# A change to a kernel

A Trainium2 kernel in raw Bass. Each change is traced through the code before it is run; then its result is given, and at the end why.

## The inputs

From the reference program:

~~~python
D_MODEL = 1024
BATCH = 1
SEQ = 128
DEPTH = 2
DEC_BATCH = 1
DEC_SEQ = 512
PAST_LEN = 128
GRID_W = 64
HEAD_DIM = 64
MLA_HEADS = 6
MLA_Q_LORA = 256
MLA_KV_LORA = 128
MLA_NOPE = 64
MLA_ROPE = 32
MLA_V = 64
NA_HEADS = 4
NA_WIN_ROWS = 8
NA_WIN_COLS = 16
GQA_HEADS = 6
GQA_KV_HEADS = 2
MIX_W = MLA_HEADS * MLA_V + NA_HEADS * HEAD_DIM + GQA_HEADS * HEAD_DIM
D_FF = -(-8 * D_MODEL // (3 * 256)) * 256
ROPE_THETA = 10000.0
Q_BLOCK = 128
EPS = 1e-6
NEG_INF = -1e30
OFF_CKV = MLA_Q_LORA
OFF_KROPE = OFF_CKV + MLA_KV_LORA
OFF_NA = OFF_KROPE + MLA_ROPE
OFF_GQA = OFF_NA + 3 * NA_HEADS * HEAD_DIM
OFF_GK = OFF_GQA + GQA_HEADS * HEAD_DIM
OFF_GV = OFF_GK + GQA_KV_HEADS * HEAD_DIM
IN_COLS = OFF_GV + GQA_KV_HEADS * HEAD_DIM
kernel_name = 'hybrid_mla_natten_gqa_diffusion_step'
~~~

The reference program's inputs, by name, type and shape:

~~~text
x_prompt: float32 [1, 128, 1024]
x_sample: float32 [1, 512, 1024]
cache_mla_ckv: float32 [1, 2, 128, 128]
cache_mla_krope: float32 [1, 2, 128, 32]
cache_na_k: float32 [1, 2, 128, 4, 64]
cache_na_v: float32 [1, 2, 128, 4, 64]
cache_gqa_k: float32 [1, 2, 128, 2, 64]
cache_gqa_v: float32 [1, 2, 128, 2, 64]
c: float32 [1, 1024]
c_ctx: float32 [1024]
w_ada: float32 [2, 1024, 6144]
b_ada: float32 [2, 6144]
norm_mix_g: float32 [2, 1024]
norm_ffn_g: float32 [2, 1024]
w_in: float32 [2, 1024, 1824]
mla_q_norm_g: float32 [2, 256]
mla_kv_norm_g: float32 [2, 128]
w_q_up: float32 [2, 256, 576]
w_kv_up: float32 [2, 128, 768]
na_rpb: float32 [2, 4, 15, 31]
gqa_q_norm_g: float32 [2, 64]
gqa_k_norm_g: float32 [2, 64]
w_out: float32 [2, 1024, 1024]
w_gate: float32 [2, 1024, 2816]
w_up: float32 [2, 1024, 2816]
w_down: float32 [2, 2816, 1024]
final_norm_g: float32 [1024]
~~~

## The kernel

This version passes the check below. Parts that the changes do not touch are left out, as marked.

~~~python
from contextlib import ExitStack
import concourse.bass as bass
from concourse import mybir
F32 = mybir.dt.float32
F32R = mybir.dt.float32r
ALU = mybir.AluOpType
ACT = mybir.ActivationFunctionType
AX = mybir.AxisListType
P = 128
DM = 1024
KD = DM // P
LAT, CTX, T = 512, 128, 640
HALF = T // 2
NT = T // P
DEPTH = 2
EPS = 1e-6
GRID_W, ROWS = 64, 8
OFF_CKV, OFF_KR, OFF_NA = 256, 384, 416
NA_Q, NA_K, NA_V = OFF_NA, OFF_NA + 256, OFF_NA + 512
OFF_G = OFF_NA + 768
G_K = OFF_G + 384
G_V = OFF_G + 512
IN_COLS = G_V + 128
IC = 8
ICW = IN_COLS // IC
QW = 576
FB = 2816 // 256
NADA = 48
ADA1 = 16
RING1, RING2, RING3 = 9, 4, 7
FIRST = list(range(ADA1))
REST = list(range(ADA1, NADA))
REST_AT = [0, 0, 5, 10, 15, 20, 24, 28, 32]
AHEAD = [list(range(NADA * b // (FB - 1), NADA * (b + 1) // (FB - 1))) for b in range(FB - 1)] + [[]]
HF_DVE = (0, 4, 7)
NORM_BANK = [5, 3, 5, 3, 5]
KEYS = 768
WIN = 713
MLA_SCALE = 96.0 ** -0.5
HD_SCALE = 0.125
HEADS = [("na", h) for h in range(4)] + [("mla", h) for h in range(6)] + [("gqa", h) for h in range(6)]
PAIR_TILE = [3, 4, 0, 1, 2, 5, 6, 7]
NH = len(HEADS)
NP = NH // 2
UNITS = 5 * NH
TS = 5 * NH + NP
NA_M = [(0, 1), (0, 2), (1, 3), (2, 3)]
NA_OFF = [0, 256, 640, 1024]
NA_COLS = 1280
def na_range(m):
    if m == 4:
        return 0, 3
    ns = [n for n in range(4) if NA_M[n][0] <= m <= NA_M[n][1]]
    return ns[0], ns[-1]
def normaliser(g):
    na = HEADS[g][0] == "na"
    return {"pool": (0, 4) if na else (0, 1, 4), "act": (1, 2) if na else (2,), "dve": (3,)}
def normalised(engine, g):
    return sum(len(normaliser(h)[engine]) for h in range(g))
def key_slot(g):
    kind, h = HEADS[g]
    return (h // 3, h % 3 == 0) if kind == "gqa" else (g % 2, True)
def prep_steps(g):
    kind, h = HEADS[g]
    if kind == "mla":
        s = [("Qa", g), ("Qb", g), ("Ka", g), ("Kb", g)]
        if h < 2:
            s.append(("Kpe", g))
        return s
    return [("Ka", g), ("Qa", g), ("Qb", g)] if key_slot(g)[1] else [("Qa", g), ("Qb", g)]
def schedule():
    def prep(g):
        steps = [("BM", g)] if g < NH and HEADS[g][0] == "na" else []
        if g < NH:
            steps += [("C", g)] + [("M",) + s for s in prep_steps(g)]
        if g >= 1 and g % 2 == 1:
            steps += [("M", "Va", g - 1), ("M", "Vb", g - 1)] if HEADS[g - 1][0] == "mla" else [("V", g - 1)]
        return steps
    slots = 5 * NH + 7
    extra = [[] for _ in range(2 * slots)]
    def spread(steps, first, count, leave=()):
        places = [i for i in range(2 * count) if i not in leave]
        for n, st in enumerate(steps):
            extra[2 * first + places[n * len(places) // len(steps)]].append(st)
# ... lines 85 to 90 left out
    order = [("BM", 0)]
# ... lines 92 to 112 left out
SCHED = schedule()
HEAD0 = [("M",) + s for s in prep_steps(0)]
MISC = [s[1:] for s in HEAD0 + SCHED if s[0] == "M"]
MISC_AT = {s: n for n, s in enumerate(MISC)}
NM = len(MISC)
T_AT = {s: n for n, s in enumerate([s for s in SCHED if s[0] in ("T", "TP")])}
S_AT = {s: n for n, s in enumerate([s for s in SCHED if s[0] == "S"])}
NV = 5
def kind_of_pair(pair):
    return HEADS[2 * pair][0]
def v_at(pair):
    return pair if pair < 2 else pair - 3
def last_t_of(g):
    return T_AT[("T", g, 4)]
def build(nc, a, out):
    ctx = ExitStack()
    with ctx:
        def sem(name):
            return ctx.enter_context(nc.semaphore(name))
        def sb(name, shape, dt=F32, scope=ctx):
            return scope.enter_context(nc.sbuf_tensor(name, shape, dt))
        x = sb("x", [P, KD, T])
        ada_w = sb("ada_w", [P, 2, DM])
        mod = sb("mod", [P, DEPTH, NADA, 2])
# ... lines 137 to 141 left out
        warm = sb("warm", [P, 1])
        b_ada = sb("b_ada", [P, DEPTH, NADA])
        norm_g = sb("norm_g", [P, DEPTH, 2, KD])
        fin_g = sb("fin_g", [P, KD])
# ... lines 146 to 160 left out
        rsum = sb("rsum", [P, UNITS])
        rinv = sb("rinv", [P, UNITS])
        s1 = ExitStack()
        bias_h = sb("bias_h", [P, 2, NA_COLS], F32, s1)
        win = sb("win", [P, WIN + 7], F32, s1)
        sb("pad_h", [P, 10 * T - 2 * NA_COLS - WIN - 7], F32, s1)
        ckvT = sb("ckvT", [P, 2, KEYS], F32R, s1)
        wkv = sb("wkv", [P, 2, KEYS], F32R, s1)
        s1.close()
        hT = sb("hT", [P, KD, 2, T], F32R)
        s2 = ExitStack()
        tn = sb("tn", [P, 2, T], F32, s2)
        hf = sb("hf", [P, 2, T], F32, s2)
        sq = sb("sq", [P, 2, T], F32, s2)
        ada_w1 = sb("ada_w1", [P, RING1 - RING2, DM], F32, s2)
        sb("pad_z", [P, NT * IN_COLS - 6 * T - (RING1 - RING2) * DM], F32, s2)
        ada_wq = sb("ada_wq", [P, RING2 - 2, DM], F32, s2)
        s2.close()
        s3 = ExitStack()
        act = sb("act", [P, 2, 2, T], F32R, s3)
        sl = sb("sl", [P, 2, HALF], F32, s3)
# ... lines 182 to 184 left out
        dw_raw = sb("dw_raw", [P, 2, DM], F32, s3)
        s3.close()
        s8 = ExitStack()
        sb("pad_wo", [P, 2 * 2 * T + 2 * 2 * HALF], F32, s8)
        ada_wf = sb("ada_wf", [P, RING3 - 2, DM], F32, s8)
        junk_f = sb("junk_f", [P, 2, DM], mybir.dt.bfloat16, s8)
        s8.close()
        z = sb("z", [P, NT, IN_COLS])
        qm = sb("qm", [P, NT, QW])
        sb("z_end", [P, 32])
        s4 = ExitStack()
        wi_raw = sb("wi_raw", [P, 2, KD, ICW], F32, s4)
        wi = sb("wi", [P, 2, 2, KD, ICW], F32R, s4)
        s6 = ExitStack()
        silu_c = sb("silu_c", [P, 2, DM], F32, s6)
        s6.close()
        cqT = sb("cqT", [P, 2, 2, T], F32R, s4)
        wq_raw = sb("wq_raw", [P, 2, QW], F32, s4)
        wq = sb("wq", [P, 2, 2, QW], F32R, s4)
        s4.close()
        s5 = ExitStack()
        gw_raw = sb("gw_raw", [P, 2, KD, 256], F32, s5)
        gw = sb("gw", [P, 2, 2, KD, 256], F32R, s5)
        dw = sb("dw", [P, 2, 2, DM], F32R, s5)
        silu_f = sb("silu_f", [P, 2, DM], F32, s5)
        s5.close()
        V = sb("V", [P, 2, 2, 6, 192], F32R)
        K = sb("K", [P, 2, 2, KEYS], F32R)
        Q = sb("Q", [P, 2, 2, T], F32R)
        pT = sb("pT", [P, 2, 2, 512], F32R)
        probs = sb("probs", [P, 2, 4, T])
        probs_p = sb("probs_p", [P, 4, P])
        ztmp = sb("ztmp", [P, 512])
        wkv_raw = sb("wkv_raw", [P, KEYS])
        ps = ctx.enter_context(nc.psum_tensor("ps", [P, 8, 512], F32))
        const_in = sem("const_in")
        x_in = sem("x_in")
        small_in = sem("small_in")
        ones_set = sem("ones_set")
        cond_in = sem("cond_in")
        silu_done = sem("silu_done")
        ada_in = [sem(f"ada_in{i}") for i in range(RING1)]
        ada_done = sem("ada_done")
        coef_done = sem("coef_done")
        sq_ready = sem("sq_ready")
        acc_dve = sem("acc_dve")
        acc_pool = sem("acc_pool")
        sq_summed = sem("sq_summed")
        ss_done = sem("ss_done")
        rms_ready = sem("rms_ready")
# ... lines 235 to 308 left out
        dots = sem("dots")
# ... lines 310 to 316 left out
        XD = KD + FB * KD
        def settled(eng, passed):
            eng.sem_inc(passed, 1)
        block = ctx.enter_context(nc.Block())
        def v_slots(pair, q, t0, n):
            v = V[:, pair % 2, q, t0:t0 + n, :]
            return bass.AP(tensor=v.tensor, offset=v.offset, ap=[list(v.ap[0]), [192, n], [128, 2], [1, 64]])
        def v_sources(g, q):
            kind, h = HEADS[g]
            pair = g // 2
            res = []
            for slot in range(2):
                c0 = NA_V + 64 * (h + slot) if kind == "na" else G_V + 64 * ((h + slot) // 3)
                cc = 64 * (h + slot) if kind == "na" else 64 * ((h + slot) // 3)
                cache = vc_na if kind == "na" else vc_g
                d0 = 128 * slot
                res.append((V[:, pair % 2, q, 0:NT, d0:d0 + 64], z[:, 0:NT, c0:c0 + 64], V[:, pair % 2, 0, 0:NT, d0:d0 + 64]))
                res.append((V[:, pair % 2, q, 5, d0:d0 + 64], cache[:, cc:cc + 64], V[:, pair % 2, 0, 5, d0:d0 + 64]))
            return res
        def ring_of(l, t):
            if l:
                return RING3, t
            return (RING1, t) if t < ADA1 else (RING2, t - ADA1)
        def ada_slot(l, t):
            ring, n = ring_of(l, t)
            slot = n % ring
            if slot < 2:
                where = ada_w[:, slot]
            elif l:
                where = ada_wf[:, slot - 2]
            elif slot < RING2:
                where = ada_wq[:, slot - 2]
            else:
                where = ada_w1[:, slot - RING2]
            return where, ada_in[slot], 16 * (len(slot_users(l, t)) + 1), l * NADA + t
        def slot_users(l, t):
            slot = ring_of(l, t)[1] % ring_of(l, t)[0]
            tiles = [(m, u) for m in range(l + 1) for u in range(t if m == l else NADA)]
            return [(m, u) for m, u in tiles if ring_of(m, u)[1] % ring_of(m, u)[0] == slot]
        def in_flight(u, lag):
            return ([u - lag] if u >= lag else []) + (list(range(UNITS - lag, UNITS)) if u == UNITS - 1 else [])
        def reciprocals(ve, l, u):
            for w in in_flight(u, 2):
                ve.wait_ge(exp_done, l * UNITS + w + 1)
                ve.reciprocal(rinv[:, w:w + 1], rsum[:, w:w + 1]).then_inc(rinv_ready, 1)
                norm_unit(ve, "dve", l, w)
        def norm_unit(eng, who, l, u):
# ... lines 364 to 380 left out
                settled(eng, passed_po)
                eng.tensor_scalar(t, t, rinv[:, u:u + 1], None, ALU.mult).then_inc(p_ready, 1)
        @block.sync
        def _(sp):
            def ada_load(l, t):
                dst, arrived, _, _ = ada_slot(l, t)
                before = slot_users(l, t)
                if before:
                    m, u = before[-1]
                    sp.wait_ge(dots, 2 * (m * NADA + u + 1))
                sp.dma_start(dst, a["w_adaT"][l, t * P:(t + 1) * P, :]).then_inc(arrived, 16)
            def wi_load(l, c):
                if c >= 2:
                    sp.wait_ge(wi_ready, l * IC + c - 1)
                sp.dma_start(wi_raw[:, c % 2], a["w_in"][l, :, c * ICW:(c + 1) * ICW]
                             .rearrange("(k p) n -> p k n", p=P)).then_inc(wi_in[c % 2], 16)
            for l in range(DEPTH):
                if l == 0:
                    sp.dma_start(silu_c[:], a["cond"].unsqueeze(0).broadcast_to([P, 2, DM])).then_inc(cond_in, 16)
                    for t in FIRST:
                        ada_load(l, t)
                        if t == 12:
                            wi_load(l, 0)
                else:
                    sp.wait_ge(gate_ready, 2 * l * FB)
                    sp.wait_ge(up_ready, 2 * l * FB)
                    wi_load(l, 0)
                    sp.wait_ge(x_done, l * XD + 1)
                wi_load(l, 1)
                sp.dma_start(kv_g[:], a["kv_g"][l:l + 1, :].to_broadcast([P, P])).then_inc(small_in, 16)
                sp.dma_start(g8[:], a["g8"][l:l + 1, :].to_broadcast([P, 512])).then_inc(small_in, 16)
# ... lines 412 to 441 left out
                for o in range(KD):
# ... lines 443 to 446 left out
                    if o == 1:
# ... lines 448 to 451 left out
                        if l + 1 < DEPTH:
                            sp.dma_start(silu_f[:], a["cond"].unsqueeze(0).broadcast_to([P, 2, DM])).then_inc(cond_in, 16)
                if l + 1 < DEPTH:
                    sp.wait_ge(y_ps, l * XD + KD)
# ... lines 456 to 474 left out
        def _(pe):
            def split_mm(dst, lh, ll, rh, rl, start, stop):
                pe.matmul(dst, lh, rh, start=start, stop=False, skip_group_check=True)
                pe.matmul(dst, lh, rl, start=False, stop=False, skip_group_check=True)
                return pe.matmul(dst, ll, rh, start=False, stop=stop, skip_group_check=True)
            def token_sums(n, tile, first, last):
                bank = NORM_BANK[n]
                for t in range(NT):
                    m = pe.matmul(ps[:, bank, 2 * t:2 * t + 2], tile[:, t * P:(t + 1) * P], ones[:, 0:2],
                                  start=first and t == 0, stop=last, skip_group_check=True)
                return m
            def spread_rstd(n):
                pe.wait_ge(rstd5_ready, n + 1)
                for t in range(NT):
                    m = pe.matmul(ps[:, 6 + t // 4, (t % 4) * P:(t % 4 + 1) * P], rstd5[:, t:t + 1].broadcast_to([P, P]), ident[:],
                                  start=True, stop=True, skip_group_check=True)
                m.then_inc(rstd_ready, 1)
            def end_norm(n):
                pe.wait_ge(acc_pool, n // 2 * (KD - 3))
                pe.wait_ge(x_done, n // 2 * XD)
                token_sums(n, rstd, True, False)
                for k in (KD - 2, KD - 1):
                    pe.wait_ge(sq_ready, n * KD + k + 1)
                    m = token_sums(n, sq[:, k % 2], False, k == KD - 1)
                m.then_inc(ss_done, 1)
                spread_rstd(n)
            prev7 = [None]
            def take7(l):
                done, per_layer, n = prev7[0]
                pe.wait_ge(done, l * per_layer + n)
            def misc_step(l, what, g):
# ... lines 506 to 514 left out
                if what == "Qa" or (what == "Ka" and kind != "mla") or what == "Qb":
                    ts_ = range(4) if what != "Qb" else [4]
                    for t in ts_:
# ... lines 518 to 522 left out
                        else:
                            qc = (NA_Q if kind == "na" else OFF_G) + 64 * h
                            kc = NA_K + 64 * h if kind == "na" else G_K + 64 * (h // 3)
                            c0 = kc if what == "Ka" else qc
                            if kind == "gqa" and what == "Ka" and h == 0 and t == 0:
                                pe.wait_ge(g_roped, l * 4 + 4)
                                pe.wait_ge(g_norm, l * NT + NT)
                                settled(pe, passed_pe)
                            m = pe.transpose(ps[0:64, 7, o0:o0 + P], z[:, t, c0:c0 + 64], ident[:])
                            if what == "Qb" and key_slot(g)[1]:
                                m = pe.transpose(ps[0:64, 7, P:2 * P], z[:, t, kc:kc + 64], ident[:])
                elif what in ("Ka", "Kb"):
# ... lines 535 to 537 left out
                    m = split_mm(ps[0:64, 7, 0:c1 - c0], wkv[:, 0, h * P:h * P + 64], wkv[:, 1, h * P:h * P + 64],
                                 ckvT[:, 0, c0:c1], ckvT[:, 1, c0:c1], True, True)
                elif what == "Kpe":
                    for t in range(4):
                        m = pe.transpose(ps[0:96, 7, t * P:(t + 1) * P], z[:, t, OFF_KR - 64:OFF_NA], ident[:])
                else:
                    tiles = [0, 1, 2, 3] if what == "Va" else [4, 5]
                    for n, t in enumerate(tiles):
                        k0 = {4: 640, 5: LAT}.get(t, t * P)
                        src = [wkv[:, q, h * P:(h + 2) * P].rearrange("p (a b) -> p a b", a=2)[:, :, 64:P] for q in range(2)]
                        m = split_mm(ps[:, 7, n * P:(n + 1) * P], ckvT[:, 0, k0:k0 + P], ckvT[:, 1, k0:k0 + P],
                                     src[0], src[1], True, True)
                m.then_inc(misc_ps, 1)
                prev7[0] = (misc_done, NM, MISC_AT[(what, g)] + 1)
            pe.wait_ge(ones_set, 1)
            for l in range(DEPTH):
                if l == 0:
                    for k in range(KD):
                        pe.wait_ge(sq_ready, k + 1)
                        m = token_sums(0, sq[:, k % 2], k == 0, k == KD - 1)
                        if k == KD - 1:
                            m.then_inc(ss_done, 1)
                        else:
                            m.then_inc(sq_summed, 1)
                    pe.wait_ge(const_in, 16 * 7)
                    spread_rstd(0)
                for c in range(IC):
                    pe.wait_ge(wi_ready, l * IC + c + 1)
                    if c == 0:
                        for k in range(KD):
                            pe.wait_ge(h_ready, l * 2 * KD + k + 1)
                            for t in range(NT):
                                m = split_mm(ps[:, t, 0:ICW], hT[:, k, 0, t * P:(t + 1) * P], hT[:, k, 1, t * P:(t + 1) * P],
                                             wi[:, 0, 0, k, :], wi[:, 0, 1, k, :], k == 0, k == KD - 1)
# ... lines 572 to 609 left out
                def flush():
                    if pending:
                        pending.pop()()
# ... lines 613 to 689 left out
                        def pvp(pair=pair, n=n):
                            pe.wait_ge(pT_ready, l * TS + n + 1)
                            take7(l)
                            for slot in range(2):
                                lh, ll = (V[:, pair % 2, q, 4, 64 * slot:64 * slot + P] for q in range(2))
                                cols = slice(slot * P, (slot + 1) * P)
                                m = split_mm(ps[:, 7, 0:P], lh, ll, pT[:, n % 2, 0, cols], pT[:, n % 2, 1, cols],
                                             slot == 0, slot == 1)
                            m.then_inc(pv_done, 1)
                            prev7[0] = (o_ready, 2 * NP, 2 * pair + 2)
# ... lines 700 to 718 left out
                pe.wait_ge(sq_ready, n * KD + KD)
                token_sums(n, sq[:, (KD - 1) % 2], False, True).then_inc(ss_done, 1)
                spread_rstd(n)
                def gate_up(j, w, hf_, k):
                    cols = slice(hf_ * HALF, (hf_ + 1) * HALF)
                    return split_mm(ps[:, 4 * j + 2 * w + hf_, 0:HALF], gw[:, w, 0, k, j * P:(j + 1) * P],
                                    gw[:, w, 1, k, j * P:(j + 1) * P], hT[:, k, 0, cols], hT[:, k, 1, cols],
                                    k == 0, k == KD - 1)
# ... lines 727 to 754 left out
                    def down(o, j, hf_):
                        cols = slice(hf_ * HALF, (hf_ + 1) * HALF)
                        return split_mm(ps[:, 2 * (o % 4) + hf_, 0:HALF], dw[:, 0, j, o * P:(o + 1) * P],
                                        dw[:, 1, j, o * P:(o + 1) * P], act[:, j, 0, cols], act[:, j, 1, cols],
                                        j == 0, j == 1)
# ... lines 760 to 784 left out
        def _(sc):
            def square(n, x_first, k):
                sc.wait_ge(x_done, x_first + k)
                if k >= 2:
                    if n % 2:
                        sc.wait_ge(acc_dve, n // 2 * (KD - 2) + max(1, k - 2))
                    else:
                        sc.wait_ge(acc_pool, (n // 2 - 1) * (KD - 3) + max(1, k - 2))
                sc.activation(sq[:, k % 2], x[:, k], ACT.Square).then_inc(sq_ready, 1)
            def rms(n):
                sc.wait_ge(ss_done, n + 1)
                sums = ps[:, NORM_BANK[n], 0:2 * NT].rearrange("p (t a) -> p t a", a=2)[:, :, 0]
                sc.activation(rms5[:], sums, ACT.Sqrt, scale=1.0 / DM, bias=eps[:]).then_inc(rms_ready, 1)
            def modulated(l, nrm):
                base = l * 2 * KD + nrm * KD
                own = (2 * l + nrm) * (KD - len(HF_DVE))
                sc.wait_ge(coef_done, l * 2 + nrm + 1)
                for k in range(KD):
                    sc.wait_ge(tn_ready, base + k + 1)
                    if k not in HF_DVE and k >= 2:
                        sc.wait_ge(h_ready, base + k - 1)
                    out = hT[:, k, 0] if k in HF_DVE else hf[:, k % 2]
                    for q, (c0, c1) in enumerate(((0, LAT), (LAT, T))):
                        i = sc.activation(out[:, c0:c1], tn[:, k % 2, c0:c1], ACT.Identity,
                                          bias=mod[:, l, 24 * nrm + k, q:q + 1], scale=coef[:, nrm, k, q:q + 1])
                    if k in HF_DVE:
                        i.then_inc(h_hi, 1)
                    else:
                        own += 1
                        i.then_inc(hf_act, 1)
                        sc.wait_ge(hf_act, own)
                        sc.activation(hT[:, k, 0], hf[:, k % 2], ACT.Copy).then_inc(h_hi, 1)
            def cached_keys(l, g):
                kind, h = HEADS[g]
                gb, (kb, new_keys) = g % 2, key_slot(g)
                if g >= 2:
                    sc.wait_ge(s_ready, l * UNITS + 5 * (g - 1))
                if kind == "na":
                    sc.activation(K[:, kb, 0, LAT:640], kc_na[:, h, :], ACT.Copy).then_inc(kc_hi, 1)
                elif kind == "gqa" and new_keys:
                    sc.activation(K[:, kb, 0, LAT:640], kc_g[:, h // 3, :], ACT.Copy).then_inc(kc_hi, 1)
                elif kind == "mla" and h < 2:
                    sc.activation(K[64:96, kb, 0, LAT:640], kc_pe[64:96, :], ACT.Copy).then_inc(kc_hi, 1)
# ... lines 828 to 858 left out
            def exponentials(l, u):
# ... lines 860 to 862 left out
                sc.wait_ge(max_ready, l * UNITS + u + 1)
                if i == 0 and g >= 2:
                    sc.wait_ge(pT_ps, l * TS + last_t_of(g - 2) + 1)
                if i == 4:
# ... lines 867 to 876 left out
            for k in range(KD):
                sc.dma_start(x[:, k, :], a["x"][k * P:(k + 1) * P, :]).then_inc(x_in, 16)
            for dst, src in ((b_ada, a["b_ada"]), (norm_g, a["norm_g"]), (fin_g, a["fin_g"]), (qn_g, a["qn_g"]),
                             (rope, a["rope"]), (mask, a["mask"]), (ident, a["ident"])):
                sc.dma_start(dst[:], src).then_inc(const_in, 16)
            for l in range(DEPTH):
                if l == 0:
                    sc.wait_ge(cond_in, 16)
                    sc.activation(silu_c[:], silu_c[:], ACT.Silu).then_inc(silu_done, 1)
                    for k in range(KD):
                        if k >= 2:
                            sc.wait_ge(sq_summed, k - 1)
                        else:
                            sc.wait_ge(x_in, 16 * KD)
                        sc.activation(sq[:, k % 2], x[:, k], ACT.Square).then_inc(sq_ready, 1)
                    sc.wait_ge(ones_set, 2)
                    rms(0)
                def wi_split(c):
                    sc.wait_ge(wi_in[c % 2], 16 * (l * (IC // 2) + c // 2 + 1))
                    if c >= 2:
                        sc.wait_ge(z_ps, l * IC * NT + (c - 1) * NT)
                    sc.activation(wi[:, c % 2, 0], wi_raw[:, c % 2], ACT.Copy).then_inc(wi_hi, 1)
# ... lines 899 to 1002 left out
                def gw_split(b, j):
                    cols = slice(j * P, (j + 1) * P)
                    for w in range(2):
                        sc.activation(gw[:, w, 0, :, cols], gw_raw[:, w, :, cols], ACT.Copy).then_inc(gw_hi, 1)
# ... lines 1007 to 1014 left out
                if l + 1 < DEPTH:
                    sc.wait_ge(cond_in, 32)
                    sc.activation(silu_f[:], silu_f[:], ACT.Silu).then_inc(silu_done, 1)
                def ffn_block(b, last):
                    base = (l * FB + b) * 4
                    for j in range(2):
                        for hf_ in range(2):
                            sc.wait_ge(gu_ps, base * 2 + 4 * j + hf_ + 1)
                            sc.activation(sl[:, hf_], ps[:, 4 * j + hf_, 0:HALF], ACT.Silu).then_inc(sl_ready, 1)
                        if j == 0:
                            sc.wait_ge(dw_in, 16 * (l * FB + b) + 16)
# ... lines 1026 to 1044 left out
        def _(ve):
            def f(t):
                return t.bitcast(F32)
            def lo(dst, src, hi):
                return ve.tensor_tensor(dst, src, f(hi), ALU.subtract)
            def ada(l, t):
                w, arrived, count, n = ada_slot(l, t)
                ve.wait_ge(arrived, count)
                for q in range(2):
                    own = 2 * n + q
                    if l == 0:
                        banks = ps[:, 0:2, :] if t < ADA1 else ps[:, 6:8, :]
                        junk, after, c = banks.rearrange("p a b -> p (a b)"), own, silu_c
                    else:
                        junk, after, c = junk_f[:, q], own - 1, silu_f
                    if after:
                        ve.wait_ge(dots, after)
                    i = ve.scalar_tensor_tensor(out=junk, in0=w, scalar=1.0, in1=c[:, q], op0=ALU.mult,
                                                op1=ALU.mult, accum_out=mod[:, l, t, q:q + 1])
                    i.then_inc(dots, 1)
            def ada_bias(l, t0, t1):
                ve.wait_ge(dots, 2 * (l * NADA + t1))
                ve.tensor_tensor(mod[:, l, t0:t1, :], mod[:, l, t0:t1, :],
                                 b_ada[:, l, t0:t1].unsqueeze(2).broadcast_to([P, t1 - t0, 2]), ALU.add).then_inc(ada_done, 1)
            def coefs(l, nrm):
                t0 = 24 * nrm + 8
                ve.wait_ge(ada_done, 2 * l + nrm + 1)
                ve.scalar_tensor_tensor(out=coef[:, nrm], in0=mod[:, l, t0:t0 + KD, :], scalar=1.0,
                                        in1=norm_g[:, l, nrm, :].unsqueeze(2).broadcast_to([P, KD, 2]),
                                        op0=ALU.add, op1=ALU.mult).then_inc(coef_done, 1)
            def add_square(l, k):
                ve.wait_ge(sq_ready, (2 * l + 1) * KD + k + 1)
                if k == 1:
                    ve.tensor_tensor(rstd[:], sq[:, 0], sq[:, 1], ALU.add).then_inc(acc_dve, 1)
                elif k >= 2:
                    ve.wait_ge(acc_dve, l * (KD - 2) + k - 1)
                    ve.tensor_tensor(rstd[:], rstd[:], sq[:, k % 2], ALU.add).then_inc(acc_dve, 1)
            def inverse(n):
                ve.wait_ge(rms_ready, n + 1)
                ve.reciprocal(rstd5[:], rms5[:]).then_inc(rstd5_ready, 1)
            def spread():
                return ps[:, 6:8, :].rearrange("p a b -> p (a b)")[:, 0:T]
            def modulated(l, nrm):
                base = l * 2 * KD + nrm * KD
                own = (2 * l + nrm) * len(HF_DVE)
                ve.wait_ge(coef_done, 2 * l + nrm + 1)
                ve.wait_ge(rstd_ready, 2 * l + nrm + 1)
                for k in range(KD + 1):
                    if k < KD:
                        if k >= 2:
                            ve.wait_ge(h_hi, base + k - 1)
                        ve.tensor_tensor(tn[:, k % 2], x[:, k], spread(), ALU.mult).then_inc(tn_ready, 1)
                        if k in HF_DVE:
                            ve.wait_ge(tn_ready, base + k + 1)
                            if k >= 2:
                                ve.wait_ge(h_ready, base + k - 1)
                            own += 1
                            for q, (c0, c1) in enumerate(((0, LAT), (LAT, T))):
                                i = ve.tensor_scalar(hf[:, k % 2, c0:c1], tn[:, k % 2, c0:c1], coef[:, nrm, k, q:q + 1],
                                                     mod[:, l, 24 * nrm + k, q:q + 1], ALU.mult, ALU.add)
                            i.then_inc(hf_dve, 1)
                    if k >= 1:
                        if k - 1 in HF_DVE:
                            ve.wait_ge(hf_dve, own - (1 if k in HF_DVE else 0))
                        ve.wait_ge(h_hi, base + k)
                        lo(hT[:, k - 1, 1], hf[:, (k - 1) % 2], hT[:, k - 1, 0]).then_inc(h_ready, 1)
            def residual(l, y, o, banks, part):
                ve.wait_ge(y_ps, y)
                for hf_, c0, c1, q in ((0, 0, HALF, 0), (1, HALF, LAT, 0), (1, LAT, T, 1)):
                    s0 = c0 - hf_ * HALF
                    i = ve.scalar_tensor_tensor(out=x[:, o, c0:c1], in0=ps[:, banks + hf_, s0:s0 + c1 - c0],
                                                scalar=mod[:, l, part * KD + o, q:q + 1], in1=x[:, o, c0:c1],
                                                op0=ALU.mult, op1=ALU.add)
                i.then_inc(x_done, 1)
# ... lines 1119 to 1133 left out
            def misc_lo_part(l, what, g):
# ... lines 1135 to 1137 left out
                if what in ("Qa", "Qb"):
# ... lines 1139 to 1143 left out
                    i = ve.scalar_tensor_tensor(out=dst, in0=ps[r, 7, 0:c1 - c0], scalar=scale,
                                                in1=f(Q[r, gb, 0, c0:c1]), op0=ALU.mult, op1=ALU.subtract)
                    if what == "Qb" and kind == "mla" and h < 2:
                        i = lo(K[64:96, kb, 1, 640:KEYS], ps[64:96, 7, P:2 * P], K[64:96, kb, 0, 640:KEYS])
                    if what == "Qb" and kind != "mla" and new_keys:
                        i = lo(K[0:64, kb, 1, 640:KEYS], ps[0:64, 7, P:2 * P], K[0:64, kb, 0, 640:KEYS])
                elif what == "Ka":
# ... lines 1151 to 1158 left out
                    t0, n = (0, 4) if what == "Va" else (4, 2)
                    src = ps[:, 7, 0:n * P].rearrange("p (t a b) -> p t a b", t=n, a=2)
                    i = lo(v_slots(pair, 1, t0, n), src, v_slots(pair, 0, t0, n))
                i.then_inc(misc_done, 1)
            ve.sem_inc(x_done, 1)
            ve.sem_inc(act_ready, 1)
            for l in range(DEPTH):
                if l == 0:
                    ve.wait_ge(silu_done, 1)
                    for t in FIRST[:10]:
                        ada(l, t)
                inverse(2 * l)
                if l == 0:
                    for t in FIRST[10:]:
                        ada(l, t)
                def wi_split(c):
                    ve.wait_ge(wi_hi, l * IC + c + 1)
                    lo(wi[:, c % 2, 1], wi_raw[:, c % 2], wi[:, c % 2, 0]).then_inc(wi_ready, 1)
                wi_split(0)
                if l == 0:
                    ve.wait_ge(const_in, 16 * 7)
                    ada_bias(l, 0, ADA1)
                    coefs(l, 0)
                modulated(l, 0)
                for c in range(1, IC):
                    wi_split(c)
                    if c == IC - 1:
                        ve.wait_ge(act_own, (l + 1) * 2 * NT)
                        ve.tensor_scalar(stat[:, :, 0:1], stat[:, :, 0:1], 1.0 / 256, EPS, ALU.mult, ALU.add)
                        ve.tensor_scalar(stat[:, :, 1:2], stat[:, :, 1:2], 1.0 / P, EPS, ALU.mult, ALU.add).then_inc(cstat_ms, 1)
                    if l == 0:
                        for t in REST[REST_AT[c]:REST_AT[c + 1]]:
# ... lines 1191 to 1202 left out
                if l == 0:
                    ada_bias(l, ADA1, NADA)
                    coefs(l, 1)
                cached_keys(l, 0)
# ... lines 1207 to 1225 left out
                for s in SCHED:
                    if s[0] == "S":
# ... lines 1228 to 1234 left out
                        elif kind == "na":
# ... lines 1236 to 1238 left out
                            ve.tensor_tensor(ps[:, bk, 0:w], ps[:, bk, 0:w], bias_h[:, g % 2, NA_OFF[i]:NA_OFF[i] + w],
                                             ALU.add).then_inc(biased, 1)
                            ve.wait_ge(biased, l * 16 + 4 * g + i + 1)
                            src = ps[:, bk, 0:w + P]
                        else:
                            src = ps[:, bk:bk + 2, 0:HALF]
                        ve.tensor_reduce(negmax[:, u:u + 1], src, AX.XY if len(src.shape) == 3 else AX.X, ALU.max,
                                         negate=True).then_inc(max_ready, 1)
                        reciprocals(ve, l, u)
                    elif s[0] in ("T", "TP"):
# ... lines 1249 to 1269 left out
                    elif s[0] == "GS":
                        t = s[1]
                        ve.wait_ge(gsq, l * NT + t + 1)
                        ve.tensor_reduce(stat[:, t, 2:10], ztmp[:].rearrange("p (h d) -> p h d", h=8), AX.X, ALU.add).then_inc(gstat, 1)
                    elif s[0] == "GR":
                        ve.wait_ge(gstat, l * NT + NT)
                        ve.tensor_scalar(stat[:, :, 2:10], stat[:, :, 2:10], 1.0 / 64, EPS, ALU.mult, ALU.add).then_inc(cstat_ms, 1)
                    elif s[0] == "V":
                        g = s[1]
# ... lines 1279 to 1282 left out
                    elif s[0] == "GZ":
                        t = s[1]
                        zg = z[:, t, OFF_G:G_V].rearrange("p (h d) -> p h d", h=8)
                        if t == 0:
                            ve.wait_ge(cstat_rms, 2 * l + 2)
                            ve.reciprocal(stat[:, :, 2:10], stat[:, :, 2:10]).then_inc(cstat, 1)
                            ve.wait_ge(cstat, 2 * l + 2)
                        ve.tensor_tensor(zg, zg, stat[:, t, 2:10].unsqueeze(2).broadcast_to([P, 8, 64]), ALU.mult).then_inc(dve_own, 1)
                        ve.wait_ge(dve_own, l * NT + t + 1)
                        ve.tensor_tensor(z[:, t, OFF_G:G_V], z[:, t, OFF_G:G_V], g8[:], ALU.mult).then_inc(g_norm, 1)
# ... lines 1293 to 1299 left out
                def gate_lo(b, j):
                    cols = slice(j * P, (j + 1) * P)
                    ve.wait_ge(gw_hi, 4 * (l * FB + b) + 2 * j + 1)
                    lo(gw[:, 0, 1, :, cols], gw_raw[:, 0, :, cols], gw[:, 0, 0, :, cols]).then_inc(gate_ready, 1)
                def up_lo(b, j):
                    cols = slice(j * P, (j + 1) * P)
                    ve.wait_ge(gw_hi, 4 * (l * FB + b) + 2 * j + 2)
                    lo(gw[:, 1, 1, :, cols], gw_raw[:, 1, :, cols], gw[:, 1, 0, :, cols]).then_inc(up_ready, 1)
                def down_lo(b):
                    ve.wait_ge(dw_hi, l * FB + b + 1)
                    lo(dw[:, 1], dw_raw[:], dw[:, 0]).then_inc(dw_ready, 1)
# ... lines 1311 to 1323 left out
                    def gated(j, hf_):
                        ve.wait_ge(sl_ready, base + 2 * j + hf_ + 1)
                        ve.wait_ge(gu_ps, base * 2 + 4 * j + 2 + hf_ + 1)
                        ve.wait_ge(act_ready, base + (hf_ + 1 if j else 0) + 1)
                        ve.tensor_tensor(mm[:, hf_], sl[:, hf_], ps[:, 4 * j + 2 + hf_, 0:HALF], ALU.mult).then_inc(mm_ready, 1)
                    def act_lo(j, hf_):
                        ve.wait_ge(act_hi, base + 2 * j + hf_ + 1)
                        cols = slice(hf_ * HALF, (hf_ + 1) * HALF)
                        lo(act[:, j, 1, cols], mm[:, hf_], act[:, j, 0, cols]).then_inc(act_ready, 1)
# ... lines 1333 to 1362 left out
        def _(po):
            def rotate(own, n, d, view, cos, sin, tmp):
                w = d // 4
                halves = view.rearrange("p h (a b w) -> p h a b w", a=2, b=2)
                s4 = sin.rearrange("p (a b w) -> p a b w", a=2, b=2)
                t4 = tmp.rearrange("p h (a b w) -> p h a b w", a=2, b=2)
                for b in range(2):
                    po.tensor_tensor(t4[:, :, :, b, :], halves[:, :, :, 1 - b, :],
                                     s4[:, :, b, :].unsqueeze(1).broadcast_to([P, n, 2, w]), ALU.mult).then_inc(pool_own, 1)
                po.wait_ge(pool_own, own + 2)
                po.tensor_tensor(view, view, cos.unsqueeze(1).broadcast_to([P, n, d]), ALU.mult).then_inc(pool_own, 1)
                po.wait_ge(pool_own, own + 3)
                return po.tensor_tensor(view, view, tmp, ALU.add)
            OWN = 3 * 12
            po.memset(ones[:], 1.0).then_inc(ones_set, 1)
            po.memset(eps[:], EPS).then_inc(ones_set, 1)
            def add_squares(l):
                for k in range(1, KD - 2):
                    po.wait_ge(sq_ready, (2 * l + 2) * KD + k + 1)
                    if k == 1:
                        po.tensor_tensor(rstd[:], sq[:, 0], sq[:, 1], ALU.add).then_inc(acc_pool, 1)
                    else:
                        po.wait_ge(acc_pool, l * (KD - 3) + k - 1)
                        po.tensor_tensor(rstd[:], rstd[:], sq[:, k % 2], ALU.add).then_inc(acc_pool, 1)
            def window(l, h):
                v = a["rpb"][l, h, :]
                src = bass.AP(tensor=v.tensor, offset=v.offset, ap=[[15, 16], [1, 8], [1, WIN]])
                po.dma_start(win[:, 0:WIN], src).then_inc(win_in, 16)
# ... lines 1391 to 1449 left out
def constants():
# ... lines 1451 to 1453 left out
    def table(d):
        ax = d // 2
        inv = np.float32(10000.0) ** (-np.arange(0, ax, 2, dtype=np.float32) / np.float32(ax))
        ar, ac = row[:, None] * inv, col[:, None] * inv
        ang = np.concatenate([ar, ar, ac, ac], axis=-1).astype(np.float32)
        sign = np.repeat(np.array([-1, 1, -1, 1], np.float32), d // 4)
        return np.cos(ang), np.sin(ang) * sign
    (cg, sg), (cm, sm) = table(64), table(32)
    rope = np.stack([np.concatenate([cg, cm], 1), np.concatenate([sg, sm], 1)], 1).reshape(4, P, 2, 96)
    rope = np.ascontiguousarray(rope.transpose(1, 0, 2, 3)).astype(np.float32)
    parts = []
    for n in range(4):
        m0, m1 = NA_M[n]
        q = 16 * n + np.arange(P) // ROWS
        k = np.arange(16 * m0, 16 * (m1 + 1))
        start = np.clip(q - 8, 0, GRID_W - 16)[:, None]
        parts.append(np.where((k >= start) & (k < start + 16), 0.0, -1e30))
    mask = np.concatenate(parts, 1).astype(np.float32)
    return rope, mask, np.eye(P, dtype=np.float32)
def kernel(**inputs):
    import numpy as np
    import concourse.bacc as bacc
    from concourse.bass_utils import run_bass_kernel_spmd as run
    g = {k: np.asarray(v) for k, v in inputs.items()}
    rope, mask, ident = constants()
    xs = g["x_sample"][0].reshape(ROWS, GRID_W, DM).transpose(1, 0, 2).reshape(LAT, DM)
    rpb = np.pad(g["na_rpb"].transpose(0, 1, 3, 2), ((0, 0), (0, 0), (16, 16), (0, 0)))
    rpb = rpb.reshape(DEPTH, 4, 63 * 15)[:, :, ::-1]
    feat = lambda v: v.reshape(*v.shape[:-1], -1, P)
    arrays = {
        "x": np.concatenate([xs, g["x_prompt"][0]], 0).T,
        "cond": np.stack([g["c"][0], g["c_ctx"]]),
        "b_ada": feat(g["b_ada"]).transpose(2, 0, 1),
        "norm_g": np.stack([feat(g["norm_mix_g"]), feat(g["norm_ffn_g"])], 1).transpose(3, 0, 1, 2),
        "fin_g": feat(g["final_norm_g"]).T,
        "qn_g": feat(g["mla_q_norm_g"]).transpose(2, 0, 1),
        "kv_g": g["mla_kv_norm_g"],
        "g8": np.concatenate([np.tile(g["gqa_q_norm_g"], (1, 6)), np.tile(g["gqa_k_norm_g"], (1, 2))], 1),
        "rope": rope, "mask": mask, "ident": ident,
        "ckvT": g["cache_mla_ckv"][0].transpose(0, 2, 1),
        "krT": g["cache_mla_krope"][0].transpose(0, 2, 1),
        "na_kT": g["cache_na_k"][0].transpose(0, 3, 2, 1),
# ... lines 1496 to 1504 left out
    nc = bacc.Bacc("TRN2", target_bir_lowering=False, num_devices=1)
    arrays = {k: np.ascontiguousarray(v) for k, v in arrays.items()}
    a = {k: nc.dram_tensor("in_" + k, v.shape, F32, kind="ExternalInput").ap() for k, v in arrays.items()}
    o = {k: nc.dram_tensor("out_" + k, s, F32, kind="ExternalOutput").ap() for k, s in outs.items()}
# ... lines 1509 to 1511 left out
    ys = y[:LAT].reshape(GRID_W, ROWS, DM).transpose(1, 0, 2).reshape(1, LAT, DM)
    return (np.ascontiguousarray(y[LAT:])[None], np.ascontiguousarray(ys),
            r["out_o_ckv"][None], r["out_o_kr"][None], r["out_o_nak"].reshape(1, DEPTH, P, 4, 64),
            r["out_o_nav"].reshape(1, DEPTH, P, 4, 64), r["out_o_gk"].reshape(1, DEPTH, P, 2, 64),
            r["out_o_gv"].reshape(1, DEPTH, P, 2, 64))
~~~

## The check

Each version is built for the chip and then run in the instruction-level simulator with its race detector on. The run must end, and the outputs must be finite and agree with the reference within bounds. A version can fail by a data race, a semaphore race, a deadlock, NaN or inf, wrong values, a read of memory that it has not written, or a refusal by the build. The simulator fills memory that was never written with NaN and refuses most reads of bytes that still belong to an earlier tile.

## Change 1, to the kernel above

~~~diff
--- before.py
+++ after.py
@@ -28,7 +28,8 @@
 NADA = 48
 ADA1 = 16
 RING1, RING2, RING3 = 9, 4, 7
-FIRST = list(range(ADA1))
+BY_PE = 8
+FIRST = list(range(BY_PE, ADA1))
 REST = list(range(ADA1, NADA))
 REST_AT = [0, 0, 5, 10, 15, 20, 24, 28, 32]
 AHEAD = [list(range(NADA * b // (FB - 1), NADA * (b + 1) // (FB - 1))) for b in range(FB - 1)] + [[]]
@@ -208,6 +209,10 @@
         dw = sb("dw", [P, 2, 2, DM], F32R, s5)
         silu_f = sb("silu_f", [P, 2, DM], F32, s5)
         s5.close()
+        s7 = ExitStack()
+        ada_n = sb("ada_n", [P, BY_PE // 2, KD, 2 * P], F32, s7)
+        silu_k = sb("silu_k", [P, KD, 2], F32, s7)
+        s7.close()
         V = sb("V", [P, 2, 2, 6, 192], F32R)
         K = sb("K", [P, 2, 2, KEYS], F32R)
         Q = sb("Q", [P, 2, 2, T], F32R)
@@ -222,6 +227,10 @@
         small_in = sem("small_in")
         ones_set = sem("ones_set")
         cond_in = sem("cond_in")
+        cond_k_in = sem("cond_k_in")
+        silu_k_done = sem("silu_k_done")
+        ada_n_in = [sem(f"ada_n_in{i}") for i in range(BY_PE // 2)]
+        ada_n_ps = sem("ada_n_ps")
         silu_done = sem("silu_done")
         ada_in = [sem(f"ada_in{i}") for i in range(RING1)]
         ada_done = sem("ada_done")
@@ -336,7 +345,7 @@
         def ring_of(l, t):
             if l:
                 return RING3, t
-            return (RING1, t) if t < ADA1 else (RING2, t - ADA1)
+            return (RING1, t - BY_PE) if t < ADA1 else (RING2, t - ADA1)
         def ada_slot(l, t):
             ring, n = ring_of(l, t)
             slot = n % ring
@@ -348,10 +357,12 @@
                 where = ada_wq[:, slot - 2]
             else:
                 where = ada_w1[:, slot - RING2]
-            return where, ada_in[slot], 16 * (len(slot_users(l, t)) + 1), l * NADA + t
+            return where, ada_in[slot], 16 * (len(slot_users(l, t)) + 1), dot_at(l, t)
+        def dot_at(l, t):
+            return l * NADA + t - BY_PE
         def slot_users(l, t):
             slot = ring_of(l, t)[1] % ring_of(l, t)[0]
-            tiles = [(m, u) for m in range(l + 1) for u in range(t if m == l else NADA)]
+            tiles = [(m, u) for m in range(l + 1) for u in range(0 if m else BY_PE, t if m == l else NADA)]
             return [(m, u) for m, u in tiles if ring_of(m, u)[1] % ring_of(m, u)[0] == slot]
         def in_flight(u, lag):
             return ([u - lag] if u >= lag else []) + (list(range(UNITS - lag, UNITS)) if u == UNITS - 1 else [])
@@ -387,7 +398,7 @@
                 before = slot_users(l, t)
                 if before:
                     m, u = before[-1]
-                    sp.wait_ge(dots, 2 * (m * NADA + u + 1))
+                    sp.wait_ge(dots, 2 * dot_at(m, u) + 2)
                 sp.dma_start(dst, a["w_adaT"][l, t * P:(t + 1) * P, :]).then_inc(arrived, 16)
             def wi_load(l, c):
                 if c >= 2:
@@ -397,9 +408,14 @@
             for l in range(DEPTH):
                 if l == 0:
                     sp.dma_start(silu_c[:], a["cond"].unsqueeze(0).broadcast_to([P, 2, DM])).then_inc(cond_in, 16)
+                    sp.dma_start(silu_k[:], a["condT"]).then_inc(cond_k_in, 16)
                     for t in FIRST:
                         ada_load(l, t)
-                        if t == 12:
+                        i = t - BY_PE
+                        if i % 2 == 0:
+                            sp.dma_start(ada_n[:, i // 2], a["w_ada_first"][:, i * P:(i + 2) * P]
+                                         .rearrange("(k p) n -> p k n", p=P)).then_inc(ada_n_in[i // 2], 16)
+                        if i == 5:
                             wi_load(l, 0)
                 else:
                     sp.wait_ge(gate_ready, 2 * l * FB)
@@ -549,9 +565,19 @@
                                      src[0], src[1], True, True)
                 m.then_inc(misc_ps, 1)
                 prev7[0] = (misc_done, NM, MISC_AT[(what, g)] + 1)
+            def ada_natural(pair):
+                pe.wait_ge(ada_n_in[pair], 16)
+                for t in range(2 * pair, 2 * pair + 2):
+                    for k in range(KD):
+                        m = pe.matmul(ps[:, 3, 2 * t:2 * t + 2], ada_n[:, pair, k, (t % 2) * P:(t % 2 + 1) * P], silu_k[:, k],
+                                      start=t == 0 and k == 0, stop=k == KD - 1, skip_group_check=True)
+                m.then_inc(ada_n_ps, 1)
             pe.wait_ge(ones_set, 1)
             for l in range(DEPTH):
                 if l == 0:
+                    pe.wait_ge(silu_k_done, 1)
+                    for pair in range(BY_PE // 4):
+                        ada_natural(pair)
                     for k in range(KD):
                         pe.wait_ge(sq_ready, k + 1)
                         m = token_sums(0, sq[:, k % 2], k == 0, k == KD - 1)
@@ -559,6 +585,8 @@
                             m.then_inc(ss_done, 1)
                         else:
                             m.then_inc(sq_summed, 1)
+                    for pair in range(BY_PE // 4, BY_PE // 2):
+                        ada_natural(pair)
                     pe.wait_ge(const_in, 16 * 7)
                     spread_rstd(0)
                 for c in range(IC):
@@ -883,6 +911,8 @@
                 if l == 0:
                     sc.wait_ge(cond_in, 16)
                     sc.activation(silu_c[:], silu_c[:], ACT.Silu).then_inc(silu_done, 1)
+                    sc.wait_ge(cond_k_in, 16)
+                    sc.activation(silu_k[:], silu_k[:], ACT.Silu).then_inc(silu_k_done, 1)
                     for k in range(KD):
                         if k >= 2:
                             sc.wait_ge(sq_summed, k - 1)
@@ -1063,7 +1093,7 @@
                                                 op1=ALU.mult, accum_out=mod[:, l, t, q:q + 1])
                     i.then_inc(dots, 1)
             def ada_bias(l, t0, t1):
-                ve.wait_ge(dots, 2 * (l * NADA + t1))
+                ve.wait_ge(dots, 2 * dot_at(l, t1))
                 ve.tensor_tensor(mod[:, l, t0:t1, :], mod[:, l, t0:t1, :],
                                  b_ada[:, l, t0:t1].unsqueeze(2).broadcast_to([P, t1 - t0, 2]), ALU.add).then_inc(ada_done, 1)
             def coefs(l, nrm):
@@ -1165,11 +1195,11 @@
             for l in range(DEPTH):
                 if l == 0:
                     ve.wait_ge(silu_done, 1)
-                    for t in FIRST[:10]:
+                    for t in FIRST[:6]:
                         ada(l, t)
                 inverse(2 * l)
                 if l == 0:
-                    for t in FIRST[10:]:
+                    for t in FIRST[6:]:
                         ada(l, t)
                 def wi_split(c):
                     ve.wait_ge(wi_hi, l * IC + c + 1)
@@ -1177,7 +1207,10 @@
                 wi_split(0)
                 if l == 0:
                     ve.wait_ge(const_in, 16 * 7)
-                    ada_bias(l, 0, ADA1)
+                    ve.wait_ge(ada_n_ps, BY_PE // 2)
+                    ve.tensor_tensor(mod[:, 0, 0:BY_PE, :], ps[:, 3, 0:2 * BY_PE].rearrange("p (t q) -> p t q", q=2),
+                                     b_ada[:, 0, 0:BY_PE].unsqueeze(2).broadcast_to([P, BY_PE, 2]), ALU.add)
+                    ada_bias(l, BY_PE, ADA1)
                     coefs(l, 0)
                 modulated(l, 0)
                 for c in range(1, IC):
@@ -1483,6 +1516,8 @@
     arrays = {
         "x": np.concatenate([xs, g["x_prompt"][0]], 0).T,
         "cond": np.stack([g["c"][0], g["c_ctx"]]),
+        "condT": feat(np.stack([g["c"][0], g["c_ctx"]])).transpose(2, 1, 0),
+        "w_ada_first": g["w_ada"][0, :, :BY_PE * P],
         "b_ada": feat(g["b_ada"]).transpose(2, 0, 1),
         "norm_g": np.stack([feat(g["norm_mix_g"]), feat(g["norm_ffn_g"])], 1).transpose(3, 0, 1, 2),
         "fin_g": feat(g["final_norm_g"]).T,
~~~

### Trace

**Step 1. The diff, hunk by hunk.**
- `BY_PE = 8`; `FIRST` becomes tiles 8..15.
- New scope `s7`, opened after `s5.close()`: `ada_n` [P, 4, 8, 256] and `silu_k` [P, 8, 2].
- New semaphores `cond_k_in`, `silu_k_done`, four `ada_n_in`, `ada_n_ps`.
- `ring_of`, `ada_slot`, `dot_at`, `slot_users`, `ada_load` and `ada_bias` are renumbered so that `dots` skips eight tiles.
- SP: loads of `silu_k` and of four `ada_n` pairs; `wi_load(0, 0)` moves to `i == 5`.
- PE: `ada_natural` into bank 3, two pairs before the token sums and two after.
- ACT: Silu in place on `silu_k`.
- DVE: `FIRST[:6]` and `FIRST[6:]`; a new add from bank 3 into `mod[:, 0, 0:8]`.
- Host: arrays `condT` and `w_ada_first`.

**Step 2. Renumbered dots.** The first vector tile is t=8: `dot_at(0, 8)` = 0, so own = 0 and 1, and `if after` skips the wait at 0. For t=15, n=7 and own = 14, 15. `ada_bias(0, 8, 16)` waits for 2 * 8 = 16, which is the number of increments by then. `ada_bias(0, 16, 48)` waits for 80 = 2 * 40. The first tile of layer 1 has n = 40 and own = 80, and waits for 79 through `own - 1`, which is reachable. The printed counts agree. Waits on `dots` in left-out lines are not judged.

**Step 3. Rings.** FIRST has ring positions 0..7 of 9, so nothing is reused and `before` is empty. Tile 16 has position 0 of ring 4; its user list is [(0, 8)], it waits for dots >= 2, and its arrival count is 32 on `ada_in[0]`. Tile 20 also uses slot 0; its users are tiles 8 and 16, its count is 48, and it waits for 2 * 8 + 2 = 18, which tile 16 supplies (n=8, own 16 and 17). This closes.

**Step 4. Shapes and the host.** `feat` of [2, 1024] gives [2, 8, 128]; `transpose(2, 1, 0)` gives [128, 8, 2], which equals `silu_k`. `w_ada_first` is [1024, 1024]; columns `i * P:(i + 2) * P` give [1024, 256], rearranged to [128, 8, 256], which equals `ada_n[:, i // 2]`. The matmul takes a [128, 128] stationary and a [128, 2] moving operand, both F32 in SBUF, and writes [128, 2] in bank 3. Legal.

**Step 5. Accumulation in bank 3.** Does one `start` suffice for eight groups? `start=t == 0 and k == 0` clears the bits over the whole bank; every later tile's first matmul uses different columns 2t, 2t+1, finds clear bits and overwrites, then k = 1..7 add. This is the disjoint-column idiom that the Trainium skill's PSUM page allows. The token sums lie in bank 5 (`NORM_BANK[0]`), so their start leaves bank 3 alone. The add reads columns 0..15 after `ve.wait_ge(ada_n_ps, BY_PE // 2)` = 4, one from each pair. No PE write follows in bank 3 before the h_ready wait at c == 0, and the DVE stream reaches `modulated` only after this add. DVE junk for FIRST is in banks 0 and 1, so it does not share the bank.

**Step 6. The add's result without an increment.** ACT reads `mod[:, 0, k]` as bias after coef_done. The add is followed on DVE by `ada_bias`, which increments ada_done; `coefs` waits for it and then increments coef_done. The later vector instructions carry the signal on a strict FIFO engine, and the new add writes tiles 0..7 while ada_bias handles 8..15. No same-engine read directly follows without a wait. Closed by `ve.wait_ge(ada_done, ...)` and the coef_done wait.

**Step 7. Where does `ada_n` lie?** Scopes are closed and their bytes reused by the next allocation: `pad_z` is sized `NT * IN_COLS - 6 * T - ...` exactly so that `ada_wq` begins where `z` ends, which only makes sense if z starts at the base of s2. By that rule s4, s5, s7 and V all start at one base B after `z_end`. No persistent allocation stands between them.

IN_COLS = 1824, so ICW = 228. In words from B:
- `wi_raw` [2, 8, 228]: 0..3648, slot 0 = 0..1824, slot 1 = 1824..3648.
- `wi` [2, 2, 8, 228]: 3648..10944, slot 0 = 3648..7296.
- `silu_c`: 10944..12992.
- `ada_n`: 0..8192, pair p = 2048p..2048p+2048.
- `silu_k`: 8192..8208.

`silu_c` is clear of the new buffers, and s7 is smaller than the V..probs area (19200 words up to `wkv_raw`), so space does not grow. But `ada_n` covers all of `wi_raw` and much of `wi`; `silu_k` lies in `wi` slot 1.

**Step 8. Is `wi_load(0, 0)` ordered after the use of pair 0?** The SP order in layer 0 is: i=0 loads pair 0; i=2 pair 1; i=4 pair 2; i=5 `wi_load(0, 0)`; i=6 pair 3; then `wi_load(0, 1)`. `wi_load` waits only `if c >= 2`, so c = 0 and 1 have no wait. `ada_load` has no wait for these tiles (step 3). Thus the DMA into words 0..1824 is issued with nothing tying it to the DMA into words 0..2048, nor to PE's reads of `ada_n[:, 0]`. The latter wait for `ada_n_in[0]` and `silu_k_done`, neither of which SP observes. The Trainium skill's DMA page says two DMAs through the same engine or queue are not ordered and that only the completion semaphore orders them. This is a write against write and a write against read without order. `wi_load(0, 1)` does the same on words 1824..3648 against pairs 0 and 1.

**Step 9. The split of chunk 0.** `wi_split(c)` on ACT writes `wi[:, 0, 0]`, 1824 words from 3648 (to 5472), inside pairs 1 and 2. Its printed wait is `wi_in` only. Where it is called in the ACT stream is left out. Even if it follows `rms(0)`, that waits for ss_done, and PE reads pairs 2 and 3 after the ss_done matmul. No printed wait in the split covers those reads. DVE's low half, words 5472..7296, overlaps pairs 2 and 3, and `wi_split(0)` precedes the new `ada_n_ps` wait on DVE. A second conflict of the same kind.

**Step 10. Deadlock check.** PE waits for silu_k_done, which needs only cond_k_in and cond_in; the pairs need only their loads; ACT's squares need sq_summed from PE after pairs 0 and 1. No cycle appears.

**Step 11. Forecast.** The counts, the PSUM bits and the shapes hold. The fault met first is the overlay: `ada_n` shares bytes with `wi_raw`, and `wi_load(0, 0)` is issued without any wait on pair 0's arrival or on PE's reads. The missing order is independent of timing, so the race detector should report it; wrong values would be only its consequence. A data race is forecast.

Verdict before the run: it fails with a data race (chance of passing: 4 in 100).

### Result

The version failed with a data race.

~~~text
RaceCondition: Single-core race (core 0)
WRITE(wi_raw) without proper synchronization with prior op WRITE(ada_n) that updates ada_n_in0 to 16, but this WRITE only waited on ada_n_in0 >= 0. Both are SDMA packets (numbered per (queue, engine) ring, over the whole run, in the order their producers registered them): prior is packets on HWDGE queue of SP (qSPDynamicHW) engines 0,1,2,3,4,5,6,7,8,9,10,11,12,13,14,15 (#3 on engine 0); current is packets on HWDGE queue of SP (qSPDynamicHW) engines 0,1,2,3,4,5,6,7,8,9,10,11,12,13,14,15 (#11 on engine 0): same ring (engine 0), but no packet from #3 up to (not including) #11 carries DMB or WB, a [cut]
Prior Instruction I-55 :  SP DMACopy out=[dt.float32@ada_n_set:[[8192, 128], [256, 8], [1, 256]]] in=[dt.float32@in_w_ada_first_set:[[1024, 128], [131072, 8], [1, 256]]] queue=qSPDynamicHW mode=Copy oob_is_err=True cce_op=AluOpType.bypass single_packet=False ant_dge_precooked=True  update:S[ada_n_in0]+=16
Current Instruction I-63 :  SP DMACopy out=[dt.float32@wi_raw_set:[[3648, 128], [228, 8], [1, 228]]] in=[dt.float32@in_w_in_set:[[1824, 128], [233472, 8], [1, 228]]] queue=qSPDynamicHW mode=Copy oob_is_err=True cce_op=AluOpType.bypass single_packet=False ant_dge_precooked=True  update:S[wi_in0]+=16
~~~

## Trying a fix

Steps 7 and 8 found it: I-55 fills `ada_n[:, 0]`, I-63 is `wi_load(0, 0)` into `wi_raw`, seen only at `ada_n_in0` >= 0; the message is cut after the ring clause. Step 9's `wi` overlap shares the cause. The buffers need bytes idle until `coef_done`; `hT` offers them.

~~~diff
--- before.py
+++ after.py
@@ -169,4 +169,8 @@
         wkv = sb("wkv", [P, 2, KEYS], F32R, s1)
         s1.close()
+        s7 = ExitStack()
+        ada_n = sb("ada_n", [P, BY_PE // 2, KD, 2 * P], F32, s7)
+        silu_k = sb("silu_k", [P, KD, 2], F32, s7)
+        s7.close()
         hT = sb("hT", [P, KD, 2, T], F32R)
         s2 = ExitStack()
@@ -210,8 +214,4 @@
         silu_f = sb("silu_f", [P, 2, DM], F32, s5)
         s5.close()
-        s7 = ExitStack()
-        ada_n = sb("ada_n", [P, BY_PE // 2, KD, 2 * P], F32, s7)
-        silu_k = sb("silu_k", [P, KD, 2], F32, s7)
-        s7.close()
         V = sb("V", [P, 2, 2, 6, 192], F32R)
         K = sb("K", [P, 2, 2, KEYS], F32R)
~~~

The two buffers take 8208 of the 10240 words of `hT`, so the total does not grow. The first printed write of `hT` waits for `coef_done`, which DVE raises after `ada_n_ps` reaches 4, hence after PE's last read. The `s1` buffers share these bytes, but layer 0 would overwrite anything put there early, so their left-out writers likely come later. A left-out wait on the renumbered `dots` remains the main risk. Chance of passing: 87 in 100.

The patched version passed the check.

The run confirms the cure in the simulator; the patched version was not run on a chip. It adds no wait and gives up no part of the change. Moving both buffers together cured the `wi` overlap of step 9 too, which no run tested alone. The forecast guessed that left-out lines write the `s1` buffers later and do not wait on an old `dots` count; the pass shows no conflict there, but those lines remain unseen.

## Why change 1 failed

The Trainium skill's DMA page decides the case: sharing an engine or queue does not order two DMAs; the completion semaphore does. Before the change, `wi_load` needed no wait in layer 0 for c = 0 and 1, because no printed buffer in use earlier shared the bytes of `wi_raw`, and `silu_c` begins only behind `wi`.

A chip would be harmed too (not run): the two writes may land in either order, and `w_in` data can replace the weights before PE reads them.

The trace in hindsight. The forecast was right, by the reported cause. Steps 7 and 8 decided it. One number in step 7 is attached to the wrong area: V through `probs` is 4608 + 3072 + 2560 + 2048 + 5120 = 17408 words, all that precedes `wkv_raw` is 18432, and 19200 includes the 768 of `wkv_raw`. Space is still sufficient. Step 9 partly rests on the left-out call place of ACT's `wi_split`; its overlap, and `silu_k` inside `wi` slot 1, are absent from the patched version. The pass also bears out, in the simulator only, the `dots` counts, the bank 3 accumulation and step 6's add without an increment.

To carry over. When a raw Bass change adds a scratch buffer in a closed scope, compute which buffers share its bytes and check, in both directions, that the first write of the later buffer, DMA loads included, is ordered after the writes and the last read of the earlier one; issue order on the SP queue does not order two DMA writes.
